# A change to a kernel

A Trainium2 kernel in Tile. Each change is traced through the code before it is run; then its result is given, and at the end why.

## The inputs

From the reference program:

~~~python
D_MODEL = 2048
BATCH = 1
SEQ = 256
DEPTH = 2
CHUNK = 64
EPS = 1e-6
D_POOL = D_MODEL // 2
POOL_WINDOWS = (2, 4, 8, 16)
N_POOL_GROUPS = len(POOL_WINDOWS)
POOL_GROUP = D_POOL // N_POOL_GROUPS
D_CONV = D_MODEL // 2
CONV_K = 31
D_AB_IN = D_POOL + 2 * D_CONV
D_SHORT = D_MODEL
SHORT_K = 3
D_FF = 4 * D_MODEL
N_EVEN = (DEPTH + 1) // 2
N_ODD = DEPTH // 2
DEPTH_2 = 1
N_ATT_HEADS = 8
HEAD_DIM = 128
ATT_WIDTH = N_ATT_HEADS * HEAD_DIM
MOBA_BLOCK = 256
MOBA_TOPK = 3
Q_CHUNK = 128
N_SGU_GROUPS = 8
SGU_GROUP_DIM = 128
SGU_WIDTH = N_SGU_GROUPS * SGU_GROUP_DIM
SGU_CHUNK = 128
IN_SPLITS = (ATT_WIDTH, ATT_WIDTH, ATT_WIDTH, ATT_WIDTH,
             SGU_WIDTH, SGU_WIDTH, SGU_WIDTH,
             D_MODEL, D_MODEL)
IN_WIDTH = 4 * ATT_WIDTH + 3 * SGU_WIDTH + 2 * D_MODEL
NEG_INF = -1e30
_drawn_inputs = setup_inputs
def setup_inputs(seed=0):
    out = dict(first_inputs(seed))
    for name, value in second_inputs(seed + 1).items():
        if name != "x":
            out[name + "_2"] = value
    return out
def setup_inputs(seed=0):
    import zlib
    import numpy as np
    out = dict(_drawn_inputs(seed))
    spreads = {}
    factors = {'ffn_pre_g': 2.84,
     'ffn_post_g': 3.299,
     'conv_ln_g': 4.443,
     'conv_ln_b': 5.141,
     'norm_g_2': 8.0,
     'q_norm_g_2': 30.011,
     'k_norm_g_2': 30.722,
     'sgu_norm_g_2': 27.69,
     'b_spatial_2': 5.959}
    for name, (base, spread) in spreads.items():
        noise = np.random.default_rng([zlib.crc32(name.encode()), seed]).standard_normal(out[name].shape)
        drawn = base * np.exp(spread * noise) if base else spread * noise
        out[name] = __import__('jax').numpy.asarray(drawn.astype(out[name].dtype))
    for name, factor in factors.items():
        out[name] = (out[name] * factor).astype(out[name].dtype)
    return out
~~~

## The kernel

This version passes the check below. Parts that the changes do not touch are left out, as marked.

~~~python
from collections import deque
import numpy as np
import concourse.bacc as bacc
import concourse.bass as bass
import concourse.tile as tile
from concourse import mybir
from concourse.bass_utils import run_bass_kernel_spmd
F32 = mybir.dt.float32
F32R = mybir.dt.float32r
AF = mybir.ActivationFunctionType
ALU = mybir.AluOpType
AX = mybir.AxisListType
P = 128
S = 256
D = 2048
KT = D // P
HALF = 1024
EPS = 1e-6
TAPS = 31
NB = 6
NRAW = 4
NTMP = 10
WINDOWS = (2, 4, 8, 16)
NEG = -1e30
def stream():
# ... lines 26 to 34 stand in the diff
        def f1(c):
            fm(f"w1_{l}", [c * 8 + i for i in range(8)], grouped=(c == 0))
        def f2(c):
            out.extend(("w2", f"w2_{l}", c, d) for d in range(16))
        f1(0)
        for c in range(1, 8):
# ... lines 41 to 47 stand in the diff
    ffn(0)
    fm("sc_in", [b * 16 + j for j in range(16) for b in (1, 2, 0)], grouped=True)
    fm("sc_out", list(range(16)), grouped=True)
    ffn(1)
    for blk in (0, 2, 1, 3, 4, 5, 10, 11):
        out.extend(("as", "in2", blk, i) for i in range(8))
    fm("in2", [32 + j for j in range(8)])
    fm("in2", [24 + j for j in range(8)])
    fm("in2", [48 + j for j in range(8)])
# ... lines 57 to 64 left out
for _n, _c in (("mix_pre", 32), ("mix_post", 32), ("ffn_pre", 32), ("ffn_post", 32),
               ("pool_scale", 8), ("conv_w", 8 * TAPS), ("conv_b", 8), ("ln_g", 8),
               ("ln_b", 8), ("sc_w", 48), ("norm2", 16)):
    _vec(_n, _c)
NV = sum(v[1] for v in VEC.values())
class Body:
    def __init__(self, tc, aps):
        self.tc, self.nc, self.a = tc, tc.nc, aps
        self.seq = stream()
# ... lines 74 to 85 stand in the diff
            self.loaded += 1
    def prep(self, upto):
# ... lines 88 to 108 stand in the diff
            f()
    def take(self, key, n=1):
        for i in range(n):
            assert self.seq[self.cur + i][0] == key[0] and self.seq[self.cur + i][1] == key[1], (
                key, self.seq[self.cur + i])
# ... lines 114 to 116 left out
        self.prep(self.cur + NB)
# ... lines 118 to 121 left out
        got = [self.halves.pop(self.cur + i) for i in range(n)]
        self.cur += n
        return got
    def mm(self, ps, wt, i, xs, k, first, last, wide=True):
        h, l = wt[0][:, i * P:(i + 1) * P], wt[1][:, i * P:(i + 1) * P]
        te = self.nc.tensor
        if wide:
            te.matmul(ps[:, 0:512], h, xs[:, k, 0:512], start=first, stop=False)
            te.matmul(ps[:, 256:512], l, xs[:, k, 0:256], start=False, stop=last)
        else:
            te.matmul(ps[:, 0:256], h, xs[:, k, 0:256], start=first, stop=False)
            te.matmul(ps[:, 0:256], h, xs[:, k, 256:512], start=False, stop=False)
            te.matmul(ps[:, 0:256], l, xs[:, k, 0:256], start=False, stop=last)
    def bank(self, name="ps"):
        return self.psp.tile([P, 512], F32, name=name, tag="ps")
    def unit(self, key, xs, evac, wide=True, nh=2, k0=0):
        got = self.take(key, nh)
        ps = self.bank()
        n = nh * 8
        for k in range(n):
            self.mm(ps, got[k // 8], k % 8, xs, k0 + k, k == 0, k == n - 1, wide)
        self.pending.append(lambda: evac(ps))
# ... lines 144 to 162 stand in the diff
        ps = [self.bank() for _ in range(2)]
        te = self.nc.tensor
        for i in range(8):
            h, l = self.take(key)[0]
            for e in range(2):
                k = 2 * i + e
                if fill:
                    fill(k)
                wh, wl = h[:, e * 512:(e + 1) * 512], l[:, e * 512:(e + 1) * 512]
                for b in range(2):
                    xh = xs[:, k, b * P:(b + 1) * P]
                    xl = xs[:, k, 256 + b * P:256 + (b + 1) * P]
# ... lines 175 to 180 stand in the diff
    def small(self, n, name="sm"):
        return self.sp.tile([P, n], F32, name=name, tag=f"sm{n}", bufs={1: 2, 2: 14, 8: 16, 16: 6}[n])
    def v(self, name, i, n=1):
        o = VEC[name][0]
        return self.vec[:, o + i:o + i + n]
    def add_halves(self, out, ps):
        t = self.tmp("half")
        self.nc.scalar.activation(t, ps[:, 0:256], AF.Copy)
        self.nc.vector.tensor_tensor(out, ps[:, 256:512], t, ALU.add)
    def split(self, hi, lo, src):
        self.nc.scalar.activation(hi, src, AF.Copy)
        self.late.append(lambda: self.nc.vector.tensor_tensor(lo, src, hi.bitcast(F32), ALU.subtract))
    def stat(self, acc, src, k):
        if k == 0:
            self.nc.scalar.activation(acc, src, AF.Square)
        else:
            q = self.tmp("sq")
            self.nc.scalar.activation(q, src, AF.Square)
            self.nc.vector.tensor_tensor(acc, acc, q, ALU.add)
    def token_sums(self, tiles):
        ps = self.bank("ssq")
        n = len(tiles)
        for i, t in enumerate(tiles):
            for b in range(2):
                self.nc.tensor.matmul(ps[:, b:b + 1], t[:, b * P:(b + 1) * P], self.cst["ones"][:, 0:1],
                                      start=i == 0 and b == 0, stop=i == n - 1 and b == 1)
        return ps[:, 0:2]
    def rsqrt(self, ssq, n, w, name="rs", pool_tile=None):
        ve = self.nc.vector
        a, y, t = self.small(w), self.small(w), self.small(w)
        out = pool_tile if pool_tile is not None else self.small(w, name)
        ve.tensor_scalar(a, ssq, 1.0 / n, EPS, ALU.mult, ALU.add)
        self.nc.scalar.activation(t, a, AF.Sqrt)
        ve.reciprocal(y, t)
        u = self.small(w)
        ve.tensor_tensor(u, y, y, ALU.mult)
        w2 = self.small(w)
        ve.scalar_tensor_tensor(w2, u, -0.5, a, ALU.mult, ALU.mult)
        ve.scalar_tensor_tensor(out, w2, 1.5, y, ALU.add, ALU.mult)
        return out
    def bcast(self, col):
        dg = self.tmp("diag")
        for b in range(2):
            self.nc.vector.tensor_scalar(dg[:, b * P:(b + 1) * P], self.cst["ident"], col[:, b:b + 1], None, ALU.mult)
        ps = self.bank("bc")
        self.nc.tensor.matmul(ps[:, 0:256], self.cst["ones"], dg, start=True, stop=True)
        return ps[:, 0:256]
    def warm(self, func):
        d = self.small(1, "warm")
        self.nc.scalar.activation(d, self.cst["ones"][:, 0:1], func)
    def fill_plain(self, g):
        def fill(k):
            hi, lo = self.xs[:, k, 0:256], self.xs[:, k, 256:512]
            self.nc.scalar.activation(hi, self.x[:, k], AF.Copy, scale=g[:, k:k + 1])
# ... lines 235 to 249 stand in the diff
            for k in range(KT):
                self.stat(acc, self.x[:, k], k)
        def h1():
            ssq = self.token_sums([acc])
            self.rsqrt(ssq, D, 2, pool_tile=self.rcol)
        def h2():
            ps = self.bcast(self.rcol)
            self.nc.scalar.activation(self.rbc, ps, AF.Copy)
            self.hold = False
        nop = [lambda: None] * gap
        self.hooks.extend([h0] + nop + [h1] + nop + [h2])
    def post_rms(self, tiles, fold=None):
        ssq = self.token_sums(tiles)
        ve = self.nc.vector
        if fold is None:
            return self.rsqrt(ssq, D, 2)
        f2 = self.small(2)
        ve.tensor_tensor(f2, fold, fold, ALU.mult)
        s2 = self.small(2)
        ve.tensor_tensor(s2, ssq, f2, ALU.mult)
        y = self.rsqrt(s2, D, 2)
# ... lines 271 to 284 stand in the diff
        self.late.append(lambda: self.nc.vector.tensor_tensor(self.acc, self.acc, q, ALU.add))
        if d == KT - 3:
            self.warm(AF.Sqrt)
    def end_phase(self, fold=None):
        self.flush()
        self.run_late()
        return self.bcast(self.post_rms([self.acc, self.sq_last], fold))
    def mixer0(self):
# ... lines 293 to 327 stand in the diff
                return f
            def ev_g(j):
                def f(ps):
                    t = st["v", j]
                    s, sg = self.tmp("gs"), self.tmp("sig")
                    ve.tensor_tensor(s, ps[:, 0:256], self.rbc, ALU.mult)
                    sc.activation(sg, s, AF.Sigmoid)
                    self.late.append(lambda: ve.tensor_tensor(t[:, TAPS - 1:], t[:, TAPS - 1:], sg, ALU.mult))
                    self.bg.append(lambda: tap0(j, t))
                    self.bg.extend([lambda k=k: tap(j, t, k) for k in range(1, TAPS)])
                    self.bg.append(lambda: total(j))
                    if j == 7:
                        self.bg.extend(norm)
                return f
# ... lines 342 to 349 left out
            def total(j):
                if j == 0:
                    st["ln"] = self.lnp.tile([P, 512], F32, name="ln")
                te.matmul(st["ln"][:, 0:256], self.cst["ones"], cv[:, j], start=j == 0, stop=j == 7)
            def center(j):
                ve.scalar_tensor_tensor(cv[:, j], st["ln"][:, 0:256], -1.0 / 1024, cv[:, j], ALU.mult, ALU.add)
# ... lines 356 to 369 left out
            def ln_bc():
                st["rb"] = self.accp.tile([P, S], F32, name="lnr", tag="lnr")
                sc.activation(st["rb"], self.bcast(st["rs"]), AF.Copy)
                self.warm(AF.Silu)
                return 2
            def act(j):
                t, y = self.tmp("ln"), self.tmp("ys")
                ve.tensor_tensor(t, cv[:, j], st["rb"], ALU.mult)
                sc.activation(y, t, AF.Silu, bias=self.v("ln_b", j), scale=self.v("ln_g", j))
                self.split(xs[:, 8 + j, 0:256], xs[:, 8 + j, 256:512], y)
                return 2
            norm = [lambda: center(0)]
# ... lines 382 to 395 stand in the diff
                ve.tensor_scalar(t, ps[:, 0:256], self.v("pool_scale", i), None, ALU.mult)
                self.split(xs[:, i, 0:256], xs[:, i, 256:512], t)
            for g in range(4):
                for e in range(2):
                    ps = self.bank()
                    for k in range(2):
                        i = g * 4 + e * 2 + k
                        self.mm(ps, got[i // 8], i % 8, xp, 2 * g + k, k == 0, k == 1, wide=False)
                    self.pending.append(lambda i=2 * g + e, ps=ps: ev_pool(i, ps))
                self.flush()
            self.run_late()
            def ev_a(d):
                return lambda ps: sc.activation(m[:, d], ps[:, 0:256], AF.Copy)
# ... lines 409 to 417 stand in the diff
                self.bg.popleft()()
                if len(self.late) > 1:
                    self.run_late()
            self.run_late()
            self.rate = 1
            for d in range(16):
                self.unit(("fm", "ab_out"), xs, ev_b(d), wide=False, nh=1, k0=8)
            return self.end_phase()
    def ffn(self, l, rps):
        nc, m = self.nc, self.m
        ve, sc = nc.vector, nc.scalar
        with self.tc.tile_pool(name=f"ffn{l}", bufs=2) as p:
            hid = {}
            def ev1(c, i):
                def f(ps):
                    if i == 0:
# ... lines 434 to 442 stand in the diff
                    self.unit(("fm", f"w1_{l}"), self.xs, ev1(c, i))
            def ev2(c, d):
                def f(ps):
                    if c == 0:
                        sc.activation(m[:, d], ps[:, 0:256], AF.Copy)
                    else:
# ... lines 449 to 463 stand in the diff
            f2(7)
            return self.end_phase()
    def mixer1(self, rps):
        nc, m, xs = self.nc, self.m, self.xs
        ve, sc = nc.vector, nc.scalar
        with self.tc.tile_pool(name="sc", bufs=3) as p:
            st = {}
# ... lines 471 to 518 stand in the diff
        nc, tc, m, xs, cst = self.nc, self.tc, self.m, self.xs, self.cst
        ve, sc, te = nc.vector, nc.scalar, nc.tensor
        att, su = m[:, 0:8], m[:, 8:16]
        ss8 = lambda: self.small(8)
        scale = 128.0 ** -0.5
        st = {}
        pb = tc.tile_pool(name="b2", bufs=1)
        p0 = pb.__enter__()
        vb = p0.tile([P, 2, 1024], F32, name="vb")
        with tc.tile_pool(name="att", bufs=2) as p:
            qk = {w: p.tile([P, 8, S], F32, name=w, bufs=1) for w in "qk"}
            v = p.tile([P, 2, 1024], F32, name="v", bufs=1)
            def ev_qk(w, c):
                def f(ps):
# ... lines 533 to 546 stand in the diff
                                ve.scalar_tensor_tensor(sl, sl, rs[:, 4 * b + h:4 * b + h + 1], cst["g" + w],
                                                        ALU.mult, ALU.mult)
                        return 1
                    def turn(b):
                        pt = self.bank("tr")
                        for h in range(4):
                            te.transpose(pt[:, h * P:(h + 1) * P], t[b][:, h * P:(h + 1) * P], cst["ident"])
# ... lines 554 to 560 stand in the diff
                    for b in range(2):
                        sc.activation(dst[:, b, c * 512:(c + 1) * 512], ps[b], AF.Copy,
                                      scale=self.rcol[:, b:b + 1])
                return f
            def scores(h):
                ps = self.bank("sc")
                te.matmul(ps[:, 0:128], qk["q"][:, h, 0:128], qk["k"][:, h, 0:128], start=True, stop=True)
                te.matmul(ps[:, 128:384], qk["q"][:, h, 128:256], qk["k"][:, h], start=True, stop=True)
# ... lines 569 to 572 left out
                    ve.scalar_tensor_tensor(t[:, lo:hi], ps[:, lo:hi], scale, cst["mask"][:, ms:256],
                                            ALU.mult, ALU.add)
# ... lines 575 to 583 left out
            def turn_p(h):
                ps = self.bank("pt")
                for i in range(3):
                    te.transpose(ps[:, i * P:(i + 1) * P], st["p", h][:, i * P:(i + 1) * P], cst["ident"])
                t = st["pt", h] = p.tile([P, 384], F32, name="pt", tag="pt")
                sc.activation(t, ps[:, 0:384], AF.Copy)
                return 1
            def heads_out(h):
                ps = self.bank("o")
                t = st["pt", h]
                te.matmul(ps[:, 0:256], v[:, 0, h * P:(h + 1) * P], t[:, 0:256], start=True, stop=False)
                te.matmul(ps[:, 128:256], v[:, 1, h * P:(h + 1) * P], t[:, 256:384], start=False, stop=True)
                sc.activation(att[:, h], ps[:, 0:256], AF.Copy)
# ... lines 597 to 605 stand in the diff
            self.as_group(key, ev_tok(v, 0))
            self.drain()
            for h in range(10):
                if h < 8:
                    self.bg.append(lambda h=h: scores(h))
                if 0 <= h - 1 < 8:
                    self.bg.append(lambda h=h: turn_p(h - 1))
                if 0 <= h - 2 < 8:
                    self.bg.append(lambda h=h: heads_out(h - 2))
# ... lines 615 to 622 left out
        with tc.tile_pool(name="sgu", bufs=1) as p:
# ... lines 624 to 629 left out
            ss = p.tile([P, 16], F32, name="ss")
# ... lines 631 to 644 left out
                ve.scalar_tensor_tensor(sl, sl, st["rs"][:, 8 * b + g:8 * b + g + 1], cst["gs"], ALU.mult, ALU.mult)
# ... lines 646 to 662 left out
                def f(ps):
                    s = self.tmp("ub")
                    self.add_halves(s, ps)
                    ve.tensor_tensor(s, s, self.rbc, ALU.mult)
                    sc.activation(su[:, j], s, AF.Gelu_apprx_tanh)
                return f
            def ev_z(src, dst, j):
                def f(ps):
                    s, z = self.tmp("z"), self.tmp("sz")
                    self.add_halves(s, ps)
                    ve.tensor_tensor(s, s, self.rbc, ALU.mult)
                    sc.activation(z, s, AF.Silu)
                    def g():
                        ve.tensor_tensor(z, z, src[:, j], ALU.mult)
                        sc.activation(dst[:, j, 0:256], z, AF.Copy)
                        ve.tensor_tensor(dst[:, j, 256:512], z, dst[:, j, 0:256].bitcast(F32), ALU.subtract)
                    self.late.append(g)
                return f
            self.rate = 2
            key = ("fm", "in2")
# ... lines 683 to 693 left out
        with tc.tile_pool(name="gate", bufs=2) as p:
            def ev_gate(w):
                def f(ps):
                    s = self.tmp("g")
                    self.add_halves(s, ps)
                    ve.tensor_tensor(s, s, self.rbc, ALU.mult)
                    z = st["gate", w] = p.tile([P, S], F32, name="gate" + w, tag="gate" + w)
                    sc.activation(z, s, AF.Sigmoid)
                return f
            def ev_proj(w, d):
                def f(ps):
                    s = self.tmp("y")
                    self.add_halves(s, ps)
                    if w == "a":
                        ve.tensor_tensor(m[:, d], s, st["gate", w], ALU.mult)
                    else:
                        ve.tensor_tensor(s, s, st["gate", w], ALU.mult)
                        ve.tensor_tensor(m[:, d], m[:, d], s, ALU.add)
                return f
            for d in range(16):
                self.unit(key, xs, ev_gate("a"))
                self.unit(key, xs, ev_gate("b"))
                self.unit(("fm1", "pa"), xa, ev_proj("a", d), nh=1)
                self.unit(("fm1", "pb"), xb, ev_proj("b", d), nh=1)
            def ev_out(d):
                def f(ps):
                    t = p.tile([P, S], F32, name="res", tag="res", bufs=4)
                    ve.tensor_tensor(t, self.x[:, d], ps[:, 0:256], ALU.add)
                    ve.tensor_tensor(t, t, ps[:, 256:512], ALU.add)
                    nc.sync.dma_start(self.a["out"][:, d], t)
                return f
# ... lines 725 to 732 stand in the diff
        pb.__exit__(None, None, None)
    def drain(self):
        while self.bg:
            self.bg.popleft()()
        self.run_late()
    def fill_split(self, src):
        def fill(k):
            hi, lo = self.xs[:, k, 0:256], self.xs[:, k, 256:512]
            self.nc.scalar.activation(hi, src[:, k], AF.Copy)
            self.nc.vector.tensor_tensor(lo, src[:, k], hi.bitcast(F32), ALU.subtract)
        return fill
    def build(self):
        nc, tc, a = self.nc, self.tc, self.a
        with tc.tile_pool(name="base", bufs=1) as base, \
                tc.tile_pool(name="raw", bufs=NRAW) as self.rawp, \
                tc.tile_pool(name="wts", bufs=NB) as self.hp, \
                tc.tile_pool(name="tmp", bufs=NTMP) as self.tp, \
# ... lines 750 to 757 stand in the diff
            self.vec = base.tile([P, NV], F32, name="vec")
            self.rbc = base.tile([P, S], F32, name="rbc")
            self.rcol = base.tile([P, 2], F32, name="rcol")
            cst = base.tile([P, NC], F32, name="cst")
            self.cst = {}
            o = 0
            for name, w in CST:
                self.cst[name] = cst[:, o:o + w]
                o += w
            nc.scalar.dma_start(self.vec, a["vec"])
            nc.scalar.dma_start(cst[:, 0:NSHAPE], a["cst"])
            for i, w in enumerate("qks"):
                nc.scalar.dma_start(self.cst["g" + w], a["rows"][i].partition_broadcast(P))
            rps = self.mixer0()
            rps = self.ffn(0, rps)
# ... lines 773 to 790 stand in the diff
    def fm(w):
        kt, n = w.shape[0] // P, w.shape[1] // P
        return w.reshape(kt // 8, 8, P, n, P).transpose(3, 0, 2, 1, 4)
    in2 = i["w_in_2"][0]
    pw = i["pool_w"][0].reshape(2, 2, 2, P, 2, P)
    src = {"ab_in": fm(i["ab_w_in"][0]), "ab_out": fm(i["ab_w_out"][0]),
           "pool": pw.transpose(0, 3, 1, 4, 2, 5)[None],
# ... lines 798 to 811 stand in the diff
    x = i["x"][0].reshape(S, KT, P).transpose(2, 1, 0)
    cols = {"mix_pre": columns(i["mix_pre_g"]), "mix_post": columns(i["mix_post_g"]),
            "ffn_pre": columns(i["ffn_pre_g"]), "ffn_post": columns(i["ffn_post_g"]),
            "pool_scale": columns(i["pool_scale"]),
            "conv_w": i["conv_w"][0].reshape(TAPS, 8, P).transpose(2, 1, 0).reshape(P, -1),
            "conv_b": columns(i["conv_b"]), "ln_g": columns(i["conv_ln_g"]), "ln_b": columns(i["conv_ln_b"]),
            "sc_w": i["sc_conv_w"][0].reshape(3, KT, P).transpose(2, 1, 0).reshape(P, -1),
# ... lines 819 to 825 stand in the diff
    ins = arrays({n: np.asarray(v) for n, v in inputs.items()})
    nc = bacc.Bacc("TRN2", target_bir_lowering=False, num_devices=1)
    aps = {n: nc.dram_tensor(f"{n}_dram", list(v.shape), mybir.dt.from_np(v.dtype), kind="ExternalInput").ap()
           for n, v in ins.items()}
    aps["out"] = nc.dram_tensor("out_dram", [P, KT, S], F32, kind="ExternalOutput").ap()
# ... lines 831 to 833 left out
    got = r.results[0]["out_dram"]
    return np.ascontiguousarray(got.transpose(2, 1, 0)).reshape(1, S, D)
~~~

## The check

Each version is built for the chip and then run in the instruction-level simulator with its race detector on. The run must end, and the outputs must be finite and agree with the reference within bounds. A version can fail by a data race, a semaphore race, a deadlock, NaN or inf, wrong values, a read of memory that it has not written, or a refusal by the build. The simulator fills memory that was never written with NaN and refuses most reads of bytes that still belong to an earlier tile. Tile gives a tile its slot at its first write; tiles of one tag take their slots in the order in which the code first writes them, while other ready work may be reordered; a deadlock over slots is found when the kernel is built.

## Change 1, to the kernel above

~~~diff
--- before.py
+++ after.py
@@ -26,9 +26,8 @@
     out = []
     def fm(arr, units, grouped=False):
         if grouped:
-            for h in range(2):
-                out.extend(("fm", arr, u, h) for u in units[:3])
-            units = units[3:]
+            out.extend(("g4", arr, tuple(units[:4]), i) for i in range(8))
+            units = units[4:]
         for u in units:
             out.extend(("fm", arr, u, h) for h in range(2))
     def ffn(l):
@@ -41,7 +40,9 @@
             f1(c)
             f2(c - 1)
         f2(7)
-    fm("ab_in", [b * 8 + j for j in range(8) for b in range(3)], grouped=True)
+    fm("ab_in", [8 + b * 8 + j for j in range(7) for b in range(2)], grouped=True)
+    out.extend(("raw", "ab_u", blk, i) for blk in range(2) for i in range(8))
+    fm("ab_in", [15, 23])
     out.extend(("pool", "pool", 0, h) for h in range(2))
     for h in range(2):
         out.extend(("fm", "ab_out", d, h) for d in range(16))
@@ -74,12 +75,13 @@
         self.n = len(self.seq)
         self.cur = self.prepped = self.loaded = 0
         self.raws, self.halves = {}, {}
-        self.pending, self.late = [], []
+        self.pending, self.late, self.waiting = [], [], []
         self.hooks, self.bg = deque(), deque()
         self.hold = False
         self.rate = 1
     def dma(self, upto):
-        while self.loaded < min(upto, self.n):
+        live = [j for j in self.halves if j >= self.cur and self.seq[j][0] == "raw"]
+        while self.loaded < min(upto, self.n, min(live + [self.n]) + NRAW):
             t = self.rawp.tile([P, HALF], F32, name="raw", tag="raw")
             self.nc.sync.dma_start(t, self.a["w"][self.loaded])
             self.raws[self.loaded] = t
@@ -88,21 +90,31 @@
         while self.prepped < min(upto, self.n):
             j = self.prepped
             self.dma(j + 1)
+            if j not in self.raws:
+                break
             raw = self.raws.pop(j)
+            self.prepped += 1
+            if self.seq[j][0] == "raw":
+                self.halves[j] = raw
+                self.dma(self.prepped + NRAW)
+                continue
             h = self.hp.tile([P, HALF], F32R, name="wh", tag="wh")
             l = self.hp.tile([P, HALF], F32R, name="wl", tag="wl")
             self.nc.scalar.activation(h, raw, AF.Copy)
             self.nc.vector.tensor_tensor(l, raw, h.bitcast(F32), ALU.subtract)
             self.halves[j] = (h, l)
-            self.prepped += 1
             if self.cur:
                 self.dma(self.prepped + NRAW)
     def flush(self):
-        if self.hold:
-            return
         todo, self.pending = self.pending, []
         for f in todo:
-            f()
+            rest = f()
+            if callable(rest):
+                self.waiting.append(rest)
+        if not self.hold:
+            todo, self.waiting = self.waiting, []
+            for f in todo:
+                f()
     def run_late(self):
         todo, self.late = self.late, []
         for f in todo:
@@ -144,19 +156,23 @@
     def group(self, key, fill, evacs, wide=True, first=False):
         xs = self.xs
         if first:
-            for i, n in enumerate((1, 3, 4, 6)):
-                self.nc.sync.dma_start(self.x[:, 4 * i:4 * i + 4], self.a["x"][:, 4 * i:4 * i + 4])
-                for k in range(4 * i, 4 * i + 4):
+            for k in range(0, KT, 2):
+                self.nc.sync.dma_start(self.x[:, k:k + 2], self.a["x"][:, k:k + 2])
+                fill(k)
+                fill(k + 1)
+                if k < 12:
+                    self.prep(k // 2 + 1)
+        ps = [self.bank() for _ in range(4)]
+        for i in range(8):
+            h, l = self.take(("g4", key[1]))[0]
+            for e in range(2):
+                k = 2 * i + e
+                if not first:
                     fill(k)
-                self.prep(n)
-            fill = lambda k: None
-        got = self.take((key[0], key[1]), 6)
-        ps = [self.bank() for _ in range(3)]
-        for k in range(KT):
-            fill(k)
-            for u in range(3):
-                self.mm(ps[u], got[(k // 8) * 3 + u], k % 8, xs, k, k == 0, k == KT - 1, wide)
-        for u in range(3):
+                for u in range(4):
+                    o = (e * 4 + u) * P
+                    self.mm(ps[u], (h[:, o:o + P], l[:, o:o + P]), 0, xs, k, k == 0, k == KT - 1, wide)
+        for u in range(4):
             self.pending.append(lambda u=u: evacs[u](ps[u]))
     def as_group(self, key, evac, fill=None):
         xs = self.xs
@@ -175,6 +191,16 @@
                     te.matmul(ps[b], xh, wh, start=k == 0, stop=False)
                     te.matmul(ps[b], xh, wl, start=False, stop=False)
                     te.matmul(ps[b], xl, wh, start=False, stop=k == KT - 1)
+        self.pending.append(lambda: evac(ps))
+    def raw_group(self, key, xf, evac):
+        ps = [self.bank() for _ in range(2)]
+        for i in range(8):
+            w = self.take(key)[0]
+            for e in range(2):
+                k = 2 * i + e
+                for b in range(2):
+                    self.nc.tensor.matmul(ps[b], xf[:, k, b * P:(b + 1) * P], w[:, e * 512:(e + 1) * 512],
+                                          start=k == 0, stop=k == KT - 1)
         self.pending.append(lambda: evac(ps))
     def tmp(self, name="tmp", w=S):
         return self.tp.tile([P, w], F32, name=name, tag="tmp")
@@ -235,15 +261,15 @@
             self.nc.vector.scalar_tensor_tensor(lo, self.x[:, k], g[:, k:k + 1], hi.bitcast(F32),
                                                 ALU.mult, ALU.subtract)
         return fill
-    def fill_post(self, gpost, rps, g):
+    def fill_post(self, rps, g):
         m, plain = self.m, self.fill_plain(g)
         def fill(k):
             t = self.tmp("upd")
-            self.nc.vector.scalar_tensor_tensor(t, m[:, k], gpost[:, k:k + 1], rps, ALU.mult, ALU.mult)
+            self.nc.vector.tensor_tensor(t, m[:, k], rps, ALU.mult)
             self.nc.vector.tensor_tensor(self.x[:, k], self.x[:, k], t, ALU.add)
             plain(k)
         return fill
-    def prenorm_hooks(self, gap=0):
+    def prenorm_hooks(self, gap=2):
         acc = self.accp.tile([P, S], F32, name="acc", tag="acc")
         self.hold = True
         def h0():
@@ -271,14 +297,16 @@
         out = self.small(2)
         ve.tensor_tensor(out, y, fold, ALU.mult)
         return out
-    def m_stat(self, d):
-        m = self.m
+    def m_stat(self, d, g):
+        m, gain = self.m, lambda: self.nc.scalar.activation(m[:, d], m[:, d], AF.Copy, scale=g[:, d:d + 1])
         if d == 0:
             self.acc = self.accp.tile([P, S], F32, name="acc", tag="acc")
             self.nc.scalar.activation(self.acc, m[:, d], AF.Square)
+            gain()
             return
         q = self.tmp("sq")
         self.nc.scalar.activation(q, m[:, d], AF.Square)
+        gain()
         if d == KT - 1:
             self.sq_last = q
             return
@@ -293,35 +321,27 @@
         nc, tc, xs, m = self.nc, self.tc, self.xs, self.m
         ve, sc, te = nc.vector, nc.scalar, nc.tensor
         with tc.tile_pool(name="l0", bufs=1) as p, tc.tile_pool(name="l0r", bufs=3) as pr:
-            u = p.tile([P, 8, 16 + S], F32, name="u")
-            ve.memset(u[:, :, 0:16], 0.0)
+            ut = p.tile([P, 2, 1024], F32, name="ut")
+            win = p.tile([P, 4, 384], F32, name="win")
+            nc.scalar.dma_start(win, self.a["win"])
             cv = p.tile([P, 8, S], F32, name="cv")
             xp = p.tile([P, 8, 512], F32R, name="xp")
             st = {}
-            def ev_u(j):
-                def f(ps):
-                    ve.tensor_tensor(u[:, j, 16:], ps[:, 0:256], self.rbc, ALU.mult)
-                    if j % 2:
-                        pool(j // 2)
-                return f
-            def pool(g):
-                w = WINDOWS[g]
-                pair = u[:, 2 * g:2 * g + 2]
-                src, step = pair, 1
-                while step < w:
-                    nxt = pr.tile([P, 2, 16 + S], F32, name="win", tag="win")
-                    lo = 2 * step - 1
-                    ve.tensor_tensor(nxt[:, :, lo:], src[:, :, lo:], src[:, :, lo - step:16 + S - step], ALU.add)
-                    src, step = nxt, step * 2
-                ve.tensor_tensor(src[:, :, 16:15 + w], src[:, :, 16:15 + w],
-                                 self.cst["pcorr"][:, None, 16 * g:16 * g + w - 1].to_broadcast([P, 2, w - 1]),
-                                 ALU.mult)
-                pd = pr.tile([P, 2, S], F32, name="pd", tag="pd", bufs=2)
-                ve.scalar_tensor_tensor(pd, src[:, :, 16:], 1.0 / w, pair[:, :, 16:], ALU.mult, ALU.subtract)
-                self.split(xp[:, 2 * g:2 * g + 2, 0:256], xp[:, 2 * g:2 * g + 2, 256:512], pd)
+            def ev_u(c):
+                def f(ps):
+                    for b in range(2):
+                        sc.activation(ut[:, b, c * 512:(c + 1) * 512], ps[b], AF.Copy, scale=self.rcol[:, b:b + 1])
+                return f
+            def pool(j):
+                ps = self.bank("pool")
+                g = j // 2
+                te.matmul(ps[:, 0:256], ut[:, 0, j * P:(j + 1) * P], win[:, g, 0:256], start=True, stop=False)
+                te.matmul(ps[:, 128:256], ut[:, 1, j * P:(j + 1) * P], win[:, g, 256:384], start=False, stop=True)
+                sc.activation(xp[:, j, 0:256], ps[:, 0:256], AF.Copy)
+                ve.tensor_tensor(xp[:, j, 256:512], ps[:, 0:256], xp[:, j, 0:256].bitcast(F32), ALU.subtract)
             def ev_v(j):
                 def f(ps):
-                    t = pr.tile([P, TAPS - 1 + S], F32, name="vt", tag="vt", bufs=5)
+                    t = pr.tile([P, TAPS - 1 + S], F32, name="vt", tag="vt", bufs=8)
                     st["v", j] = t
                     ve.memset(t[:, 0:TAPS - 1], 0.0)
                     ve.tensor_tensor(t[:, TAPS - 1:], ps[:, 0:256], self.rbc, ALU.mult)
@@ -382,14 +402,32 @@
             for i in range(1, 8):
                 norm += [lambda i=i: center(i), lambda i=i: var(i - 1)]
             norm += [lambda: var(7), ln_rs, ln_bc] + [lambda j=j: act(j) for j in range(8)]
-            self.rate = 4
+            g = self.v("mix_pre", 0, 16)
+            acc = self.accp.tile([P, S], F32, name="acc", tag="acc")
+            plain = self.fill_plain(g)
+            def fill(k):
+                plain(k)
+                self.stat(acc, self.x[:, k], k)
             key = ("fm", "ab_in")
-            self.group(key, self.fill_plain(self.v("mix_pre", 0, 16)), [ev_u(0), ev_v(0), ev_g(0)], wide=False, first=True)
-            self.prenorm_hooks()
-            for j in range(1, 8):
-                self.unit(key, xs, ev_u(j), wide=False)
+            self.hold = True
+            self.group(key, fill, [ev_v(0), ev_g(0), ev_v(1), ev_g(1)], wide=False, first=True)
+            self.rsqrt(self.token_sums([acc]), D, 2, pool_tile=self.rcol)
+            sc.activation(self.rbc, self.bcast(self.rcol), AF.Copy)
+            self.hold = False
+            self.rate = 3
+            for j in range(2, 7):
                 self.unit(key, xs, ev_v(j), wide=False)
                 self.unit(key, xs, ev_g(j), wide=False)
+            for k in range(KT):
+                sc.activation(m[:, k], self.x[:, k], AF.Copy, scale=g[:, k:k + 1])
+            self.rate = 10
+            for c in range(2):
+                self.raw_group(("raw", "ab_u"), m, ev_u(c))
+            self.rate = 3
+            self.unit(key, xs, ev_v(7), wide=False)
+            self.unit(key, xs, ev_g(7), wide=False)
+            for j in range(8):
+                pool(j)
             got = self.take(("pool", "pool"), 2)
             def ev_pool(i, ps):
                 t = self.tmp("mix")
@@ -409,9 +447,9 @@
             def ev_b(d):
                 def f(ps):
                     ve.tensor_tensor(m[:, d], m[:, d], ps[:, 0:256], ALU.add)
-                    self.m_stat(d)
-                return f
-            self.rate = 8
+                    self.m_stat(d, self.v("mix_post", 0, 16))
+                return f
+            self.rate = 4
             for d in range(16):
                 self.unit(("fm", "ab_out"), xs, ev_a(d), wide=False, nh=1)
             while self.bg:
@@ -434,9 +472,11 @@
                         hid[c] = p.tile([P, 8, 512], F32R, name="hid", tag="hid")
                     s, a, q = self.tmp("s"), self.tmp("relu"), self.tmp("a2")
                     self.add_halves(s, ps)
-                    ve.scalar_tensor_tensor(a, s, 0.0, self.rbc, ALU.max, ALU.mult)
-                    sc.activation(q, a, AF.Square)
-                    self.split(hid[c][:, i, 0:256], hid[c][:, i, 256:512], q)
+                    def rest():
+                        ve.scalar_tensor_tensor(a, s, 0.0, self.rbc, ALU.max, ALU.mult)
+                        sc.activation(q, a, AF.Square)
+                        self.split(hid[c][:, i, 0:256], hid[c][:, i, 256:512], q)
+                    return rest
                 return f
             def f1(c, first=0):
                 for i in range(first, 8):
@@ -449,15 +489,15 @@
                         ve.tensor_tensor(m[:, d], m[:, d], ps[:, 0:256], ALU.add)
                     ve.tensor_tensor(m[:, d], m[:, d], ps[:, 256:512], ALU.add)
                     if c == 7:
-                        self.m_stat(d)
+                        self.m_stat(d, self.v("ffn_post", 16 * l, 16))
                 return f
             def f2(c):
                 for d in range(16):
                     self.unit(("w2", f"w2_{l}"), hid[c], ev2(c, d), nh=1)
-            fill = self.fill_post(self.v("mix_post", 16 * l, 16), rps, self.v("ffn_pre", 16 * l, 16))
-            self.group(("fm", f"w1_{l}"), fill, [ev1(0, i) for i in range(3)])
+            fill = self.fill_post(rps, self.v("ffn_pre", 16 * l, 16))
+            self.group(("fm", f"w1_{l}"), fill, [ev1(0, i) for i in range(4)])
             self.prenorm_hooks()
-            f1(0, 3)
+            f1(0, 4)
             for c in range(1, 8):
                 f1(c)
                 f2(c - 1)
@@ -471,48 +511,50 @@
             r2 = p.tile([P, S], F32, name="r2", bufs=1)
             def ev_c(j):
                 def f(ps):
-                    if j == 0:
-                        ve.tensor_tensor(r2, self.rbc, self.rbc, ALU.mult)
-                    st["c"] = p.tile([P, S], F32, name="c", tag="c")
-                    self.add_halves(st["c"], ps)
+                    st["c", j] = p.tile([P, S], F32, name="c", tag="c")
+                    self.add_halves(st["c", j], ps)
                 return f
             def ev_u(j):
                 def f(ps):
-                    s = self.tmp("u")
+                    s = p.tile([P, S], F32, name="u", tag="u")
                     self.add_halves(s, ps)
-                    t = st["t"] = p.tile([P, 2 + S], F32, name="cu", tag="cu")
-                    ve.memset(t[:, 0:2], 0.0)
-                    ve.tensor_tensor(s, s, r2, ALU.mult)
-                    ve.tensor_tensor(t[:, 2:], s, st["c"], ALU.mult)
-                    o = st["o"] = p.tile([P, S], F32, name="co", tag="co")
-                    ve.tensor_scalar(o, t[:, 0:S], self.v("sc_w", 3 * j), None, ALU.mult)
-                    for k in (1, 2):
-                        ve.scalar_tensor_tensor(o, t[:, k:k + S], self.v("sc_w", 3 * j + k), o, ALU.mult, ALU.add)
+                    ve.tensor_tensor(s, s, st["c", j], ALU.mult)
+                    def rest():
+                        if j == 0:
+                            ve.tensor_tensor(r2, self.rbc, self.rbc, ALU.mult)
+                        t = p.tile([P, 2 + S], F32, name="cu", tag="cu")
+                        ve.memset(t[:, 0:2], 0.0)
+                        ve.tensor_tensor(t[:, 2:], s, r2, ALU.mult)
+                        o = st["o", j] = p.tile([P, S], F32, name="co", tag="co")
+                        ve.tensor_scalar(o, t[:, 0:S], self.v("sc_w", 3 * j), None, ALU.mult)
+                        for k in (1, 2):
+                            ve.scalar_tensor_tensor(o, t[:, k:k + S], self.v("sc_w", 3 * j + k), o,
+                                                    ALU.mult, ALU.add)
+                    return rest
                 return f
             def ev_b(j):
                 def f(ps):
-                    s = self.tmp("b")
+                    s = p.tile([P, S], F32, name="b", tag="b")
                     self.add_halves(s, ps)
-                    ve.tensor_tensor(m[:, j], s, st["o"], ALU.mult)
+                    return lambda: ve.tensor_tensor(m[:, j], s, st["o", j], ALU.mult)
                 return f
             key = ("fm", "sc_in")
-            fill = self.fill_post(self.v("ffn_post", 0, 16), rps, self.v("mix_pre", 16, 16))
-            self.group(key, fill, [ev_c(0), ev_u(0), ev_b(0)])
+            evs = [e(j) for j in range(16) for e in (ev_c, ev_u, ev_b)]
+            fill = self.fill_post(rps, self.v("mix_pre", 16, 16))
+            self.group(key, fill, evs[:4])
             self.prenorm_hooks()
-            for j in range(1, 16):
-                self.unit(key, xs, ev_c(j))
-                self.unit(key, xs, ev_u(j))
-                self.unit(key, xs, ev_b(j))
+            for e in evs[4:]:
+                self.unit(key, xs, e)
             def ev_o(d):
                 def f(ps):
                     self.add_halves(m[:, d], ps)
-                    self.m_stat(d)
+                    self.m_stat(d, self.v("mix_post", 16, 16))
                 return f
             self.flush()
             self.run_late()
             key = ("fm", "sc_out")
-            self.group(key, self.fill_split(m), [ev_o(d) for d in range(3)])
-            for d in range(3, 16):
+            self.group(key, self.fill_split(m), [ev_o(d) for d in range(4)])
+            for d in range(4, 16):
                 self.unit(key, xs, ev_o(d))
             return self.end_phase(fold=self.rcol)
     def hybrid(self, rps):
@@ -533,14 +575,19 @@
                     t = [p.tile([P, 512], F32, name="tok", tag="tok", bufs=4) for _ in range(2)]
                     ss = self.small(8)
                     for b in range(2):
-                        sc.activation(t[b], ps[b], AF.Copy, scale=self.rcol[:, b:b + 1])
+                        sc.activation(t[b], ps[b], AF.Copy)
                     for b in range(2):
                         q = p.tile([P, 512], F32, name="tsq", tag="tsq", bufs=1)
                         sc.activation(q, t[b], AF.Square)
                         ve.tensor_reduce(ss[:, 4 * b:4 * b + 4], q.rearrange("p (h d) -> p h d", h=4),
                                          AX.X, ALU.add)
                     def norm():
+                        r8 = self.rcol[:, :, None].to_broadcast([P, 2, 4])
+                        halves = lambda a: a.rearrange("p (b h) -> p b h", b=2)
+                        for _ in range(2):
+                            ve.tensor_tensor(halves(ss), halves(ss), r8, ALU.mult)
                         rs = self.rsqrt(ss, 128, 8)
+                        ve.tensor_tensor(halves(rs), halves(rs), r8, ALU.mult)
                         for b in range(2):
                             for h in range(4):
                                 sl = t[b][:, h * P:(h + 1) * P]
@@ -554,7 +601,7 @@
                         sc.activation(qk[w][:, 4 * c:4 * c + 4, b * P:(b + 1) * P],
                                       pt.rearrange("p (h t) -> p h t", h=4), AF.Copy)
                         return 1
-                    self.bg.extend([norm, lambda: 1, lambda: 1, lambda: turn(0), lambda: turn(1)])
+                    return lambda: self.bg.extend([norm, lambda: 1, lambda: 1, lambda: turn(0), lambda: turn(1)])
                 return f
             def ev_tok(dst, c):
                 def f(ps):
@@ -597,9 +644,9 @@
                 return 1
             self.rate = 1
             key = ("as", "in2")
-            fill = self.fill_post(self.v("ffn_post", 16, 16), rps, self.v("norm2", 0, 16))
+            fill = self.fill_post(rps, self.v("norm2", 0, 16))
             self.as_group(key, ev_qk("q", 0), fill)
-            self.prenorm_hooks(gap=1)
+            self.prenorm_hooks()
             self.as_group(key, ev_qk("k", 0))
             self.as_group(key, ev_qk("q", 1))
             self.as_group(key, ev_qk("k", 1))
@@ -725,8 +772,8 @@
             self.flush()
             self.run_late()
             key = ("fm", "out2")
-            self.group(key, self.fill_split(m), [ev_out(d) for d in range(3)])
-            for d in range(3, 16):
+            self.group(key, self.fill_split(m), [ev_out(d) for d in range(4)])
+            for d in range(4, 16):
                 self.unit(key, xs, ev_out(d))
             self.flush()
         pxa.__exit__(None, None, None)
@@ -750,8 +797,7 @@
                 tc.tile_pool(name="small", bufs=4) as self.sp, \
                 tc.tile_pool(name="acc", bufs=2) as self.accp, \
                 tc.tile_pool(name="ps", bufs=7, space=bass.MemoryType.PSUM) as self.psp, \
-                tc.tile_pool(name="ln", bufs=1, space=bass.MemoryType.PSUM) as self.lnp, \
-                tc.manual_schedule():
+                tc.tile_pool(name="ln", bufs=1, space=bass.MemoryType.PSUM) as self.lnp:
             self.x = base.tile([P, KT, S], F32, name="x")
             self.m = base.tile([P, KT, S], F32, name="m")
             self.xs = base.tile([P, KT, 512], F32R, name="xs")
@@ -773,18 +819,22 @@
             rps = self.mixer1(rps)
             rps = self.ffn(1, rps)
             self.hybrid(rps)
-CST = (("ident", P), ("ones", P), ("mask", 2 * P), ("pcorr", 64), ("gq", P), ("gk", P), ("gs", P))
+CST = (("ident", P), ("ones", P), ("mask", 2 * P), ("gq", P), ("gk", P), ("gs", P))
 NC = sum(w for _, w in CST)
 NSHAPE = NC - 3 * P
 def shape_constants():
     t = np.arange(P)
     mask = np.zeros((P, 2 * P), np.float32)
     mask[:, P:] = np.where(t[None, :] <= t[:, None], 0.0, NEG)
-    corr = np.ones((4, 16), np.float32)
+    return np.concatenate([np.eye(P, dtype=np.float32), np.ones((P, P), np.float32), mask], axis=1)
+def window_means():
+    s, t = np.arange(S)[:, None], np.arange(S)[None, :]
+    out = np.empty((P, len(WINDOWS), 384), np.float32)
     for g, w in enumerate(WINDOWS):
-        corr[g, :w - 1] = w / np.arange(1, w, dtype=np.float32)
-    return np.concatenate([np.eye(P, dtype=np.float32), np.ones((P, P), np.float32), mask,
-                           np.broadcast_to(corr.reshape(1, 64), (P, 64))], axis=1).astype(np.float32)
+        a = np.where((s <= t) & (t - s < w), 1.0 / np.minimum(t + 1, w), 0.0) - (s == t)
+        out[:, g, 0:256] = a[0:P]
+        out[:, g, 256:384] = a[P:, P:]
+    return out
 def columns(a):
     return np.asarray(a).reshape(-1, P).T
 def weight_stream(i):
@@ -798,14 +848,19 @@
            "sc_in": fm(i["sc_w_in"][0]), "sc_out": fm(i["sc_w_out"][0]),
            "in2": fm(in2), "pa": fm(i["w_proj_a_2"][0]), "pb": fm(i["w_proj_b_2"][0]),
            "out2": fm(i["w_out_2"][0])}
-    as2 = in2.reshape(8, 2, P, 22, 512).transpose(3, 0, 2, 1, 4)
+    by_row = {n: w.reshape(8, 2, P, -1, 512).transpose(3, 0, 2, 1, 4)
+              for n, w in (("in2", in2), ("ab_u", i["ab_w_in"][0]))}
     for l in range(2):
         src[f"w1_{l}"] = fm(i["ffn_w1"][l])
         src[f"w2_{l}"] = i["ffn_w2"][l].reshape(8, 8, P, 16, P).transpose(0, 3, 2, 1, 4)
     seq = stream()
     out = np.empty((len(seq), P, HALF), np.float32)
     for j, (kind, name, a, b) in enumerate(seq):
-        part = (as2 if kind == "as" else src[name])[a, b]
+        if kind == "g4":
+            for q, u in enumerate(a):
+                out[j].reshape(P, 2, 4, P)[:, :, q] = src[name][u, b // 4, :, 2 * (b % 4):2 * (b % 4) + 2]
+            continue
+        part = (by_row[name] if kind in ("as", "raw") else src[name])[a, b]
         out[j].reshape(part.shape)[...] = part
     return out
 def arrays(i):
@@ -819,7 +874,7 @@
             "norm2": columns(i["norm_g_2"])}
     c = np.ascontiguousarray
     return {"x": c(x), "w": weight_stream(i), "vec": c(np.concatenate([cols[n] for n in VEC], axis=1)),
-            "cst": shape_constants(),
+            "cst": shape_constants(), "win": window_means(),
             "rows": c(np.stack([i["q_norm_g_2"], i["k_norm_g_2"], i["sgu_norm_g_2"]])),
             "wsp": c(i["w_spatial_2"][0].transpose(2, 0, 1)), "bsp": c(i["b_spatial_2"].reshape(1, -1))}
 def kernel(**inputs):
~~~

### Trace

1. Hunks in diff order.
- `stream`: grouped units become 8 "g4" entries of four units; "ab_in" loses its u columns, which become 16 "raw" entries.
- `__init__`/`dma`/`prep`: new `waiting` list; raw tiles (tag raw, 4 slots) can stay live until a matmul.
- `flush`: first halves run even under `hold`; returned callables wait.
- `group`: four banks, one take per two k. New `raw_group`: two banks.
- `fill_post`, `m_stat`: the post gain moves into `m`. `prenorm_hooks`: default gap 0 to 2.
- `mixer0`: pooling by matmul with `ut`, `win`; vt 5 to 8 slots; inline norm; new rates.
- `ffn`, `mixer1`, `ev_qk`: evacuations split in two; tags u and b are new, 3 slots each.
- `build`: `tc.manual_schedule()` goes. Host side: `window_means`, new weight packing.

2. Raw slots: can a DMA want a slot whose reader comes later in the code? The cap is `min(live + [self.n]) + NRAW`. With raw r the oldest live entry, loads stop at r+3, which is four tiles. At the take of r+1, tile r+4 needs r's slot, and r's four matmuls were emitted before that take. After the last raw, `live` is empty, and the prepped fm entries have already read their raw tiles in the conversion. `if j not in self.raws: break` stops the preparation cleanly at the cap. No cycle here.

3. wh/wl have 6 slots. `prep(self.cur + NB)` reaches entry cur+5, whose slot belonged to cur-1, consumed by matmuls already emitted. In the first group `prep(k // 2 + 1)` makes entries 0 to 5 for k=0..10: six. Closed.

4. Weight packing. `src[name][u, b // 4, :, 2 * (b % 4):...+2]` fills [P, 2, P]; the kernel reads offset `(e * 4 + u) * P` at k=2i+e. For i=5, e=1: k=11, host half 1, rows 2 and 3, so 8+3=11. It matches. "ab_in" starts 8, 16, 9, 17, matching v0, g0, v1, g1; "sc_in" starts with c, u, b, c, matching `evs[:4]`.

5. Pooling. `m` gets x·g before `raw_group`; `ut` scales rows by `rcol`; `win` holds a[0:P] and a[P:, P:]. The block s>=128, t<128 is zero by causality. The first matmul starts columns 0 to 255, the second accumulates into 128 to 255 with `start=False`, where the Trainium skill (PSUM) says bits set by the first make it add. The mean minus the identity reproduces the old result, including short windows through `np.minimum(t + 1, w)`. `win` is loaded whole by a DMA before use.

6. Norm gains. `m_stat` squares before `gain()` scales `m`, so the statistic uses ungained values, and `fill_post` drops the gain. In `ev_qk`, ss times r twice, then rs times r, equals normalising the r-scaled values with the same EPS. Values agree.

7. PSUM: group 4 banks plus `rps` is 5; mixer0's group plus ssq and bcast is at most 6 of 7. `ln` has its own bank. Holding no longer pins banks.

8. mixer1 under hold: hooks are h0, nop, nop, h1, nop, nop, h2, seven entries. The body of `take` that pops them is left out; the printed nops as spacers and the unit-wise use suggest one hook per take, which is the assumption here. First flush: c0, u0, b0, c1; then u1, b1, c2, u2, b2. Tags u and b reach three live tiles, exactly the 3 slots, before h2 releases.

9. ffn under hold: is there room in tag tmp, 10 slots? The first half is `self.add_halves(s, ps)`, which writes a "half" tile and then `s`, both tag tmp. `rest` is the only reader of `s`; `a` and `q` have no slot until `rest` writes them. Take 1 after the group flushes four evacuations: 4 live `s`. Takes 2 to 6 flush one unit each: 9 live. At take 6 the demand is 8 + half + s = 10, which just fits.

10. Take 7, hook before flush: h2 runs `bcast`, whose diag is a tenth tile and is released by its matmul. `hold` becomes False. `flush` still runs `for f in todo: rest = f()` first: half takes slot ten, then `s` needs an eleventh. Half is released only by the instruction that writes this `s`. The nine older `s` are read only by the `rest` calls, emitted in the second loop. If instead flush precedes the hook, take 7 still evacuates the tenth unit with nine live, and the same eleventh slot is wanted.

11. Can the scheduler escape by running an older `rest` first? `ve.scalar_tensor_tensor(a, s, 0.0, self.rbc, ...)` first-writes `a`, also tag tmp. First writes in a tag keep code order, so `a` of unit 0 comes after the blocked `s`. No older `s` can be released, and the new `s` cannot get a slot: a closed cycle. Dropping `manual_schedule()` neither causes nor breaks it.

12. Would the seven-take span be shorter? `f1(0, 4)` gives four units, then `f1(1)` eight more, so the units flow without an intervening flush of `waiting`. Only popping two hooks per two-entry take would shorten it: h2 at take 4, about 7 live, no deadlock. That rests on the unseen lines 114 to 116 and 118 to 121, and is the main doubt.

13. Space: `ut` 8 KiB, `win` 6 KiB and three more vt slots of about 1.1 KiB are offset by removing `u` (8.5 KiB), three win tiles (about 6.4 KiB) and two pd tiles (4 KiB). mixer1 adds 6 KiB in a small pool. No refusal is visible.

14. hybrid: four tok tiles serve q0 and k0. Each as_group has 8 takes, so the hold ends before k0's evacuation; no shortage there.

15. Weighing: the arithmetic, packing and raw slots hold. The one fault found is the eleventh tmp tile in the first ffn during the lengthened hold, certain on any schedule if one hook is taken per take. The build should find a deadlock over the tmp slots; the remaining chance of a pass lies in a faster hook rate in the unseen lines.

Verdict before the run: it deadlocks (chance of passing: 36 in 100).

### Result

The version deadlocked.

~~~text
DeadlockException: Deadlock detected!
Tile s_3672 (needed by I-3677, InstTensorTensor from kernel.py::215) is waiting for a slot of tag 'tmp' of pool 'tmp' (bufs=10); all of that tag's slots are held by half_3675, s_3333, s_3339, s_3345, s_3351, s_3396, s_3447, s_3512, s_3563, s_3615.
Tile wh_4079 (needed by I-4081, InstActivation from kernel.py::103) is waiting for a slot of tag 'wh' (without tag= or offset=, a tile's tag is its name) of pool 'wts' (bufs=6); all of that tag's slots are held by wh_3937, wh_3943, wh_3992, wh_3998, wh_4047, wh_4053.
Tile raw_4083 (needed by I-4084, InstDMACopy from kernel.py::86) is waiting for a slot of tag 'raw' (without tag= or offset=, a tile's tag is its name) of pool 'raw' (bufs=4); all of that tag's slots are held by raw_3996, raw_4002, raw_4051, raw_4057.
If the tiles on a line above must be live at the same time, raise bufs= for their tag or give some of them another tag.
  line 886, in kernel: with tile.TileContext(nc) as tc:
~~~

## Trying a fix

Steps 9 to 11 found it: s_3672 is the tenth ffn sum, while half_3675 and nine held sums fill tmp's ten slots. A repair can supply separate slots for sums that survive `hold`, and spare tmp from the released tiles. mixer1's tag u likewise has no spare.

~~~diff
--- before.py
+++ after.py
@@ -471,10 +471,10 @@
                     if i == 0:
                         hid[c] = p.tile([P, 8, 512], F32R, name="hid", tag="hid")
-                    s, a, q = self.tmp("s"), self.tmp("relu"), self.tmp("a2")
+                    s = p.tile([P, S], F32, name="s", tag="s", bufs=12)
                     self.add_halves(s, ps)
                     def rest():
-                        ve.scalar_tensor_tensor(a, s, 0.0, self.rbc, ALU.max, ALU.mult)
-                        sc.activation(q, a, AF.Square)
-                        self.split(hid[c][:, i, 0:256], hid[c][:, i, 256:512], q)
+                        ve.scalar_tensor_tensor(s, s, 0.0, self.rbc, ALU.max, ALU.mult)
+                        sc.activation(s, s, AF.Square)
+                        self.split(hid[c][:, i, 0:256], hid[c][:, i, 256:512], s)
                     return rest
                 return f
@@ -517,5 +517,5 @@
             def ev_u(j):
                 def f(ps):
-                    s = p.tile([P, S], F32, name="u", tag="u")
+                    s = p.tile([P, S], F32, name="u", tag="u", bufs=4)
                     self.add_halves(s, ps)
                     ve.tensor_tensor(s, s, st["c", j], ALU.mult)
~~~

Ten or eleven sums can wait in twelve slots, and tmp keeps only short-lived tiles there. Working in place avoids a pile of squares held for the late subtraction. The ffn pool grows by 12 KiB; the printed pools come to about 194 of roughly 208 KiB per partition, so it should fit. The fourth u slot covers a hook run after the flush. The unseen lines of `take` and faults hidden by this first stop are the remaining risk. Chance of passing: 77 in 100.

The patched version passed the check.

The run confirms that sums in their own twelve slots remove the deadlock, and no second fault showed; the patched version was not run on a chip. The patch cures the fault for the check and keeps the longer hold, at 12 KiB per partition in the ffn pool. The squares still wait for the late subtraction, now in tag `s`. The fourth `u` slot rests on a guess at the left-out lines of `take`; no run tested it or the in-place writes alone.

## Why change 1 failed

The deciding rule, printed with the check, is that tiles of one tag are first written in code order. Other ready work may be reordered, but a postponed `rest` whose first act is to write a new tile of the exhausted tag is not free to go first. Before the change, `if self.hold: return` postponed whole evacuations, so no sum took a `tmp` slot until the hold ended.

On a chip. The build stops while the instructions are being ordered, so no program exists and nothing reaches a chip.

The trace in hindsight. Steps 9 to 11 decided it and hold. Steps 8 to 10 and 12 rested on the left-out lines of `take`. The message settles the doubt in step 12: two hooks per take would have released the sums at about seven. Whether h2 runs before or after the flush within a take stays open; step 10 covered both orders. Step 8 counted exactly three live `u` and `b` tiles in `mixer1`. The patched version gave `u` a fourth slot and left `b` at three, so the run does not show whether three `u` slots would have done.

To carry over. When an evacuation is split so that its first half runs during a hold, count the tiles left live until release plus the temporaries of the next first half against the tag's `bufs`. Then check whether the postponed half first-writes the same tag, since code order then keeps it from freeing anything.
